# A change to a kernel

A Trainium2 kernel in Tile. Each change is traced through the code before it is run; then its result is given, and at the end why.

## The inputs

From the reference program:

~~~python
D_MODEL = 1024
BATCH = 1
SEQ = 512
DEPTH = 2
N_MIXERS = 2
N_A = (DEPTH + 1) // 2
N_B = DEPTH // 2
D_RNN = D_MODEL
LRU_BLOCKS = 16
LRU_BW = D_RNN // LRU_BLOCKS
LRU_CONV = 4
LRU_C = 8.0
RWKV_N = 64
RWKV_H = D_MODEL // RWKV_N
R_DECAY = 64
R_AAA = 64
R_GATE = 160
GN_EPS = 64e-5
D_FF = 3 * D_MODEL
FFN_CONV = 3
RMS_EPS = 1e-6
kernel_name = 'hybrid_rglru_rwkv7_convffn'
_drawn_inputs = setup_inputs
def setup_inputs(seed: int = 0) -> dict:
    key = jax.random.key(seed)
    ks = iter(jax.random.split(key, 48))
    f32 = jnp.float32
    nrm = lambda shape, scale: jax.random.normal(next(ks), shape, f32) * scale
    uni = lambda shape, lo, hi: jax.random.uniform(next(ks), shape, f32, lo, hi)
    d = D_MODEL
    u_a = uni((N_A, D_RNN), 0.9, 0.999)
    a_init = u_a ** (1.0 / LRU_C)
    return {
        'x': nrm((BATCH, SEQ, d), 1.0),
        'lru_norm': 1.0 + nrm((N_A, d), 0.02),
        'lru_w_in': nrm((N_A, d, 2 * D_RNN), d ** -0.5),
        'lru_b_in': nrm((N_A, 2 * D_RNN), 0.01),
        'lru_conv_w': nrm((N_A, LRU_CONV, D_RNN), LRU_CONV ** -0.5),
        'lru_conv_b': nrm((N_A, D_RNN), 0.01),
        'lru_gate_w': nrm((N_A, 2, LRU_BLOCKS, LRU_BW, LRU_BW), LRU_BW ** -0.5),
        'lru_gate_b': nrm((N_A, 2, LRU_BLOCKS, LRU_BW), 0.01),
        'lru_lambda': jnp.log(a_init) - jnp.log1p(-a_init),
        'lru_w_out': nrm((N_A, D_RNN, d), D_RNN ** -0.5),
        'lru_b_out': nrm((N_A, d), 0.01),
        'rwkv_norm': 1.0 + nrm((N_B, d), 0.02),
        'rwkv_mix': uni((N_B, 6, d), 0.0, 1.0),
        'rwkv_w_rkv': nrm((N_B, 3, d, d), d ** -0.5),
        'rwkv_w0': uni((N_B, d), -5.0, -1.0),
        'rwkv_w1': nrm((N_B, d, R_DECAY), d ** -0.5),
        'rwkv_w2': nrm((N_B, R_DECAY, d), 0.1 * R_DECAY ** -0.5),
        'rwkv_a0': nrm((N_B, d), 0.1),
        'rwkv_a1': nrm((N_B, d, R_AAA), d ** -0.5),
        'rwkv_a2': nrm((N_B, R_AAA, d), 0.1 * R_AAA ** -0.5),
        'rwkv_g1': nrm((N_B, d, R_GATE), d ** -0.5),
        'rwkv_g2': nrm((N_B, R_GATE, d), R_GATE ** -0.5),
        'rwkv_k_k': 0.85 + nrm((N_B, d), 0.05),
        'rwkv_k_a': 1.0 + nrm((N_B, d), 0.05),
        'rwkv_r_k': nrm((N_B, RWKV_H, RWKV_N), 0.1),
        'rwkv_ln_w': 1.0 + nrm((N_B, d), 0.02),
        'rwkv_ln_b': nrm((N_B, d), 0.01),
        'rwkv_w_out': nrm((N_B, d, d), d ** -0.5),
        'ffn_norm': 1.0 + nrm((DEPTH, d), 0.02),
        'ffn_w_up': nrm((DEPTH, d, 2 * D_FF), d ** -0.5),
        'ffn_conv_w': nrm((DEPTH, FFN_CONV, D_FF), FFN_CONV ** -0.5),
        'ffn_conv_b': nrm((DEPTH, D_FF), 0.01),
        'ffn_w_down': nrm((DEPTH, D_FF, d), D_FF ** -0.5),
        'final_norm': 1.0 + nrm((d,), 0.02),
    }
def setup_inputs(seed=0):
    import zlib
    import numpy as np
    out = dict(_drawn_inputs(seed))
    spreads = {}
    factors = {'lru_norm': 3.71,
     'lru_gate_b': 8.0,
     'lru_b_out': 16.467,
     'rwkv_norm': 3.418,
     'rwkv_w1': 8.0,
     'rwkv_w2': 8.0,
     'rwkv_a0': 2.97,
     'rwkv_a1': 3.14,
     'rwkv_a2': 3.123,
     'rwkv_k_k': 3.48,
     'rwkv_ln_w': 50.344,
     'rwkv_ln_b': 64.0,
     'ffn_conv_b': 28.751,
     'final_norm': 8.036,
     'ffn_norm': 8.0}
    for name, (base, spread) in spreads.items():
        noise = np.random.default_rng([zlib.crc32(name.encode()), seed]).standard_normal(out[name].shape)
        drawn = base * np.exp(spread * noise) if base else spread * noise
        out[name] = __import__('jax').numpy.asarray(drawn.astype(out[name].dtype))
    for name, factor in factors.items():
        out[name] = (out[name] * factor).astype(out[name].dtype)
    return out
~~~

## The kernel

This version passes the check below. Parts that the changes do not touch are left out, as marked.

~~~python
from contextlib import ExitStack
import concourse.bass as bass
import concourse.tile as tile
from concourse import mybir
from concourse.masks import make_identity
F32 = mybir.dt.float32
F32R = mybir.dt.float32r
AF = mybir.ActivationFunctionType
ALU = mybir.AluOpType
AX = mybir.AxisListType
PSUM = bass.MemoryType.PSUM
DRAM = bass.MemoryType.DRAM
P = 128
D = 1024
T = 512
KB = D // P
DFF = 3072
FB = DFF // P
C = 64
NC = T // C
EPS = 1e-6
GN_EPS = 64e-5
DECAY_C = 0.6065306597126334
N4 = 21
PARAMS = [
# ... lines 26 to 33 left out
class Kernel:
    def __init__(self, ctx, tc, I, out, upto=None):
        self.ctx, self.tc, self.nc, self.I, self.out, self.upto = ctx, tc, tc.nc, I, out, upto
    def mm3(self, ps, w, x, start, stop):
        nc = self.nc
        wh, wl = w
        xh, xl = x
        nc.tensor.matmul(ps, wh, xh, start=start, stop=False)
        nc.tensor.matmul(ps, wh, xl, start=False, stop=False)
        nc.tensor.matmul(ps, wl, xh, start=False, stop=stop)
    def push(self, task, lane=0):
        self.tasks[lane].append(task)
    def background(self, n, lane=0):
        tasks = self.tasks[lane]
        self.due[lane] += n
        while self.due[lane] >= 1:
            self.due[lane] -= 1
            while tasks and next(tasks[0], None) is None:
                tasks.pop(0)
    def drain(self):
        for lane, tasks in enumerate(self.tasks):
            while tasks:
                self.background(1, lane)
    def bank(self, name="ps"):
        return self.psum.tile([P, 512], F32, tag="bank", name=name, bufs=8)
    def b4(self, dt, shape, name):
        return self.xsp.tile([P] + list(shape), dt, tag="b4", name=name, bufs=N4)
    def pair(self, name):
        t = self.b4(F32R, (2, T), name)
        return t[:, 0], t[:, 1]
    def split(self, src, hi, lo, dve=False):
        (self.nc.vector.tensor_copy if dve else self.nc.scalar.copy)(hi, src)
        self.nc.vector.tensor_tensor(lo, src, hi.bitcast(F32), ALU.subtract)
    def plan_weights(self):
        I = self.I
        plan = []
        def add(w, r0, c0, k=2):
            plan.append((w[r0 : r0 + k * P, c0 : c0 + D // k].rearrange("(k p) c -> p k c", p=P), k))
        def full(w, groups, rows=8):
            for g in groups:
                for k in range(0, rows, 2):
                    add(w, k * P, g * 512)
        def ffn(l):
            up, dn = I["ffn_w_up"][l], I["ffn_w_down"][l]
            def gu(third):
                for sub in range(2):
                    for half in range(2):
                        for k in range(0, 8, 2):
                            add(up, k * P, half * DFF + third * 1024 + sub * 512)
            def dd(third):
                for g in range(2):
                    for k in range(0, 8, 2):
                        add(dn, third * 1024 + k * P, g * 512)
# ... lines 87 to 107 left out
    def weights_load(self, upto):
        while self.n_load < min(upto, len(self.plan)):
            i = self.n_load
            src, k = self.plan[i]
            raw = self.b4(F32, (k, D // k), f"raw{i}")
            self.nc.sync.dma_start(raw, src)
            self.loaded[i] = raw
            self.n_load += 1
    def weights_split(self, upto):
        while self.n_split < min(upto, len(self.plan)):
            i = self.n_split
            self.weights_load(i + 1)
            raw = self.loaded.pop(i)
            k = self.plan[i][1]
            hi = self.b4(F32R, (k, D // k), f"wh{i}")
            lo = self.b4(F32R, (k, D // k), f"wl{i}")
            self.split(raw, hi, lo)
            self.splitted[i] = (hi, lo)
            self.n_split += 1
    def next_weights(self):
        i = self.n_used
        self.weights_load(i + 3)
        self.weights_split(i + 2)
        self.n_used += 1
        return self.splitted.pop(i)
    def project_gen(self, xs, evac, nob=4, kb=8, kc=2, join=2):
        pss = [self.bank(f"acc{o}") for o in range(nob)]
        n = kb // kc
        for cs in [[c] for c in range(n - join)] + [list(range(max(n - join, 0), n))]:
            ws = [self.next_weights() for _ in cs]
            for o in range(nob):
                for c, (wh, wl) in zip(cs, ws):
                    for k in range(kc):
# ... lines 141 to 143 left out
                        if k % 2:
# ... lines 145 to 148 left out
                            yield c + 1 if last else c if half else 0
    def project(self, *args, after=None, rate=2, rate1=0, **kw):
        for c in self.project_gen(*args, **kw):
            self.background(rate)
            self.background(rate1, 1)
            if c and after:
                after(c - 1)
    def setup(self):
        self.tasks, self.due = ([], []), [0, 0]
        nc, tc, ctx = self.nc, self.tc, self.ctx
        self.const = ctx.enter_context(tc.tile_pool(name="const", bufs=1))
        self.psum = ctx.enter_context(tc.tile_pool(name="psum", bufs=1, space=PSUM))
        self.xsp = ctx.enter_context(tc.tile_pool(name="xsp", bufs=1))
        dram = ctx.enter_context(tc.tile_pool(name="dram", bufs=1, space=DRAM))
        self.xd = dram.tile([P, KB, T], F32, name="xd")
        self.tgd = dram.tile([160, T], F32, name="tgd")
        c = self.const
        self.x = c.tile([P, KB, T], F32, name="x")
        self.ident = c.tile([P, P], F32, name="ident")
        make_identity(nc, self.ident)
        self.inv_d = c.tile([P, 1], F32, name="inv_d")
        nc.vector.memset(self.inv_d, 1.0 / D)
        half = lambda i: slice(i * 64, i * 64 + 64)
        self.masks = ms = [c.tile([P, 2, C], F32, name=f"mask{q}") for q in range(2)]
        for q in range(2):
# ... lines 174 to 178 left out
        self.mhalf = c.tile([P, 1], F32, name="mhalf")
        nc.vector.memset(self.mhalf, -0.5)
        self.pv = c.tile([P, 4 * P], F32, name="pv")
# ... lines 182 to 187 left out
    def load_params(self):
        nc, I = self.nc, self.I
        raw = self.xsp.tile([P, 4, P], F32, tag="sq", name="pvraw", bufs=3)
# ... lines 191 to 203 left out
    def params_group(self, g):
        ps = self.bank("pvps")
        self.nc.tensor.transpose(ps[:, :P], self.pvraw[:, g, :], self.ident)
        self.nc.vector.tensor_copy(self.pv[:, g * P : (g + 1) * P], ps[:, :P])
    def params_rest(self):
        nc = self.nc
        for g in range(1, 4):
            self.params_group(g)
            yield 1
        self.om = self.const.tile([P, 48], F32, name="om")
        self.oka = self.const.tile([P, 8], F32, name="oka")
        self.nkk = self.const.tile([P, 8], F32, name="nkk")
        nc.vector.tensor_scalar(self.om, self.vec("rwkv_mix", 0, 48), -1.0, 1.0, ALU.mult, ALU.add)
        nc.vector.tensor_scalar(self.oka, self.vec("rwkv_k_a", 0, 8), -1.0, 1.0, ALU.mult, ALU.add)
        nc.vector.tensor_scalar(self.nkk, self.vec("rwkv_k_k", 0, 8), -1.0, None, ALU.mult)
        yield 1
    def vec(self, name, i, n=1):
        c = self.col[name] + i
        return self.pv[:, c : c + n]
    def norm_begin(self):
        self.sqacc = self.xsp.tile([P, T], F32, tag="sq", name="sqacc", bufs=3)
    def norm_block(self, cb, gain, room=None):
# ... lines 226 to 232 left out
        else:
            sq = self.xsp.tile([P, T], F32, tag="sq", name="sq", bufs=3)
# ... lines 235 to 237 left out
    def norm_end(self):
        nc = self.nc
        ps = self.bank("ssq")
        for b in range(4):
            nc.tensor.matmul(ps[:, b : b + 1], self.sqacc[:, b * P : (b + 1) * P], self.inv_d, start=True, stop=True)
        ms = self.xsp.tile([P, 4], F32, tag="ms", name="ms", bufs=2)
        nc.vector.tensor_scalar(ms, ps[:, :4], EPS, None, ALU.add)
        return self.inverse_root(ms)
    def inverse_root(self, ms):
        nc = self.nc
        rs = self.xsp.tile([P, 4], F32, tag="rs", name="rs", bufs=2)
        nc.gpsimd.tensor_tensor(rs, ms, self.mhalf.to_broadcast([P, 4]), ALU.pow)
        pb = self.bank("rbc")
        for b in range(4):
            nc.tensor.matmul(pb[:, b * P : (b + 1) * P], rs[:, b : b + 1].to_broadcast([P, P]), self.ident, start=True, stop=True)
        rb = self.xsp.tile([P, T], F32, tag="sq", name="rb", bufs=3)
        nc.scalar.copy(rb, pb)
        return rb
    def load_x(self):
# ... lines 257 to 259 left out
        ln = self.const.tile([P, 8], F32, name="ln")
        lnr = self.const.tile([8, P], F32, name="lnr")
# ... lines 262 to 267 left out
        ps = self.bank("lnps")
        nc.tensor.transpose(ps[:, :8], lnr, self.ident[0:8, 0:8])
        nc.vector.tensor_copy(ln, ps[:, :8])
        self.ssq = self.const.tile([P, 4, 4], F32, name="ssq4")
        xs = []
        def block(cb):
            ps = self.bank("xT")
            for b in range(4):
                nc.tensor.transpose(ps[:, b * P : (b + 1) * P], xin[cb // 2][:, b, cb % 2 * P : cb % 2 * P + P], self.ident)
            hi, lo = self.pair(f"xs{cb}")
            nc.scalar.mul(hi, ps, ln[:, cb : cb + 1])
            nc.vector.scalar_tensor_tensor(lo, ps, ln[:, cb : cb + 1], hi.bitcast(F32), ALU.mult, ALU.subtract)
            xs.append((hi, lo))
            nc.vector.tensor_copy(self.x[:, cb, :], ps)
        def squares(i):
            for b in range(4):
                sq = self.xsp.tile([P, 256], F32, tag="sq", name="sqin", bufs=3)
                self.tc.keep_in_program_order(nc.scalar.activation(sq, xin[i][:, b, :], AF.Square, accum_out=self.ssq[:, b, i : i + 1]))
        return xs, block, squares
    def lru(self):
        nc, tc, I = self.nc, self.tc, self.I
        xs, block, squares = self.load_x()
        with tc.tile_pool(name="lru", bufs=1) as pool:
            def t(tag, bufs, dt=F32, n=T):
                return pool.tile([P, n], dt, tag=tag, name=tag, bufs=bufs)
# ... lines 293 to 297 left out
            gh = pool.tile([P, 2, 8, P], F32R, name="gh")
            gl = pool.tile([P, 2, 8, P], F32R, name="gl")
            nsp, sp, hsp, cb2, nb = (pool.tile([P, 8], F32, name=n) for n in ("nsp8", "sp8", "hsp8", "cb2", "nb"))
            graws = []
            def gate_weights():
                lam = self.vec("lru_lambda", 0, 8)
                y, s, s2 = (pool.tile([P, 8], F32, name=n) for n in ("spy", "sps", "sps2"))
# ... lines 305 to 342 left out
            def first(c):
# ... lines 344 to 351 left out
                elif c == 2:
                    ms = self.xsp.tile([P, 4], F32, tag="ms", name="ms", bufs=2)
# ... lines 354 to 356 left out
            def take(b, ps):
                u = us[b] = t("u", 4, n=T + 3)
                nc.vector.tensor_copy(u[:, 0:3], nb[:, b : b + 1].to_broadcast([P, 3]))
                nc.vector.tensor_tensor(u[:, 3:], ps, rbs[0], ALU.mult)
            def gates(b):
                u = us.pop(b)
                xr = t("xr", 3)
                cw = lambda j: self.vec("lru_conv_w", j * 8 + b)
                nc.vector.tensor_scalar(xr, u[:, 0:T], cw(0), cb2[:, b : b + 1], ALU.mult, ALU.add)
                for j in range(1, 4):
# ... lines 367 to 384 left out
            def recur(bs):
                for b in bs:
                    nc.scalar.activation(st[b][2], st[b][2], AF.Sqrt)
                    nc.vector.tensor_tensor(st[b][1], st[b][1], st[b][2], ALU.mult)
                    yield 1
                for b in bs:
                    r, i, th = st[b]
                    nc.scalar.activation(r, r, AF.Exp, scale=nsp[:, b : b + 1])
                    nc.vector.scalar_tensor_tensor(i, r, 1.0, i, ALU.add, ALU.mult)
                    nc.vector.tensor_tensor_scan(i, r, i, 0.0, ALU.mult, ALU.add)
                    yield 1
            outs = {}
            yn = {}
            def branch(b, ps):
                yn[b] = t("yn", 4)
                nc.vector.tensor_tensor(yn[b], ps, rbs[0], ALU.mult)
            def gated(bs):
# ... lines 402 to 404 left out
                for b in bs:
# ... lines 406 to 409 left out
                    else:
                        ox = pool.tile([P, 2, T], F32R, tag="out", name="out", bufs=4)
# ... lines 412 to 415 left out
            for g in range(2):
                self.project(xs, lambda o, ps: take(g * 4 + o, ps), after=None if g else first, rate=1.5 if g else 1, join=2 if g else 1)
                for b in range(4):
                    self.push(gates(g * 4 + b))
                self.push(recur(range(g * 4, g * 4 + 4)))
            for g in range(2):
                self.project(xs, lambda o, ps: branch(g * 4 + o, ps), rate=1.6)
                self.push(gated(range(g * 4, g * 4 + 4)))
            xs2 = {}
            self.norm_begin()
            def fin(b, ps):
                xb = self.x[:, b, :]
                nc.vector.scalar_tensor_tensor(xb, ps, self.vec("lru_b_out", b), xb, ALU.add, ALU.add)
                xs2[b] = self.norm_block(b, self.vec("ffn_norm", b))
            for g in range(2):
                self.project(outs, lambda o, ps: fin(g * 4 + o, ps))
        return xs2
    def ffn(self, l, xs, finish, after=None):
        nc, tc = self.nc, self.tc
        last = l == 1
        with tc.tile_pool(name=f"ffn{l}", bufs=1) as pool:
            def t(tag, bufs, dt=F32, n=T):
                return pool.tile([P, n], dt, tag=tag, name=tag, bufs=bufs)
            rbs = []
            gpads = [pool.tile([P, T + 2], F32, name=f"gpad{i}") for i in range(2)]
# ... lines 441 to 443 left out
            if last:
                xtok = pool.tile([P, 4, D], F32, name="xtok")
            def by_tokens():
                for b in range(4):
                    for h in range(2):
                        ps = self.bank("xtk")
                        for j in range(4):
                            nc.tensor.transpose(ps[:, j * P : (j + 1) * P], self.x[:, h * 4 + j, b * P : (b + 1) * P], self.ident)
                        nc.scalar.copy(xtok[:, b, h * 512 : (h + 1) * 512], ps)
                        yield 1
            def start(c):
                if c == 1:
                    rbs.append(self.norm_end())
                    if last:
                        self.push(by_tokens())
            def gate_up(third):
                hid = []
                for sub in range(2):
                    ges = {}
                    def gate(o, ps):
                        fb = third * 8 + sub * 4 + o
                        gp = gpads[fb % 2]
                        nc.vector.tensor_tensor(gp[:, 2:], ps, rbs[0], ALU.mult)
                        cv = t("cv", 2)
                        cw = lambda j: self.vec(f"ffn_conv_w{l}", j * FB + fb)
                        nc.scalar.activation(cv, gp[:, 0:T], AF.Identity, bias=self.vec(f"ffn_conv_b{l}", fb), scale=cw(0))
                        for j in range(1, 3):
                            nc.vector.scalar_tensor_tensor(cv, gp[:, j : j + T], cw(j), cv, ALU.mult, ALU.add)
                        ges[o] = t("ge", 5)
                        nc.scalar.activation(ges[o], cv, AF.Gelu_apprx_tanh)
                    def up(o, ps):
                        un = t("un", 2)
                        nc.vector.tensor_tensor(un, ps, rbs[0], ALU.mult)
                        nc.vector.tensor_tensor(un, un, ges[o], ALU.mult)
                        if third == 1 and o % 2:
                            hh, hl = self.pair("hid")
                        else:
                            hx = pool.tile([P, 2, T], F32R, tag="hid", name="hid", bufs=12)
                            hh, hl = hx[:, 0], hx[:, 1]
                        self.split(un, hh, hl)
                        hid.append((hh, hl))
                    self.project(xs, gate, after=None if rbs else start, rate=0.5)
                    self.project(xs, up, rate=0.5)
                return hid
            def down(third, hid):
                final = third == 2
                for g in range(2):
# ... lines 491 to 511 left out
                    else:
                        def ev(o, ps):
                            b = g * 4 + o
                            xb = self.x[:, b, :]
                            nc.vector.tensor_tensor(xb, xb, ps, ALU.add)
                            if final:
                                finish(b, t)
                        self.project(hid, ev)
            h0 = gate_up(0)
            h1 = gate_up(1)
# ... lines 522 to 528 left out
            if not last:
                after()
    def lora_weights(self):
        nc, I = self.nc, self.I
        self.lora = {}
        def rows(name):
            return I[name][0].rearrange("(k p) c -> p k c", p=P)
        def scaled(t, raw, vec, i, n):
            v = vec[:, i * 8 : i * 8 + 8].unsqueeze(2).to_broadcast([P, KB, n])
            nc.vector.tensor_tensor(t, raw, v, ALU.mult)
# ... lines 539 to 570 left out
    def rwkv(self):
        nc, tc = self.nc, self.tc
        x = self.x
        with tc.tile_pool(name="rbig", bufs=1) as big:
            PC = big.tile([P, KB, NC], F32, name="PC")
            selk = big.tile([P, KB, 8], F32, name="selk")
            early = [big.tile([P, 2, 2, T], F32R, tag=f"LT{i}", name=f"early{i}", bufs=1) for i in range(2)]
            again = lambda name, *shape, dt=F32: big.tile([P] + list(shape), dt, tag=name, name=name, bufs=1)
            self.LT = lambda i: again(f"LT{i}", 32, C)
            with tc.tile_pool(name="rl", bufs=1) as pool:
                AR, BK = ([again(f"{part}{i}", 4, 4, 4 * C) for i in range(2)] for part in ("AR", "BK"))
                mk, mr = self.rwkv_lora_k(pool, AR, BK, early)
            LTs = {}
            with tc.tile_pool(name="rk", bufs=1) as pool:
                mv = self.rwkv_krv(pool, mk, mr, AR, BK, PC, selk, LTs)
            with tc.tile_pool(name="rch", bufs=1) as pool:
                return self.rwkv_chunks(pool, mv, AR, BK, PC, selk, LTs, again)
    def mix(self, i, cb, at=None, late=False, dve=False):
        nc, h = self.nc, self.x
        mt = self.xsp.tile([P, T], F32, tag="sq", name="mt", bufs=3)
# ... lines 591 to 597 left out
        nc.vector.scalar_tensor_tensor(mt[:, 1:], h[:, cb, : T - 1], self.vec("rwkv_mix", i * 8 + cb), mt[:, 1:], ALU.mult, ALU.add)
        hi, lo = at or self.pair("mix")
        self.split(mt, hi, lo, dve)
        return hi, lo
    def mixes(self, i, out):
        for cb in range(len(out), KB):
            out.append(self.mix(i, cb, late=True, dve=i == 0))
            yield 1
    @staticmethod
    def inner(t, b):
        return t[b // 4][:, b % 4, :, C : 3 * C].rearrange("p c (q t) -> p c q t", t=C)
    @staticmethod
    def outer(t, b):
        return t[b // 4][:, b % 4].rearrange("p c (q t) -> p c q t", t=C)[:, :, 0::3, :]
    @staticmethod
    def bytok(t):
        return t.rearrange("p (c q t) -> p c q t", q=2, t=C)
    def rwkv_lora(self, xs):
        nc = self.nc
        self.drain()
        L = self.lora
        w = lambda key, cb: (L[key][0][:, cb, :], L[key][1][:, cb, :])
        ps = {}
        self.mk, rbs = [], []
        def first(*keys):
            for key in keys:
                ps[key] = self.bank("l" + key)
            for cb in range(KB):
                for key in keys:
                    self.mm3(ps[key][0:64] if key == "g2" else ps[key], w(key, cb), xs[cb], cb == 0, cb == KB - 1)
                if cb == 3 and not rbs:
                    rbs.append(self.norm_end())
        def mixes(n):
            for cb in range(len(self.mk), n):
                nc.vector.scalar_tensor_tensor(self.x[:, cb, :], self.x[:, cb, :], self.vec("rwkv_norm", cb), rbs[0], ALU.mult, ALU.mult)
                self.mk.append(self.mix(1, cb))
        first("wa0", "wa1")
        mixes(4)
        first("g0", "g1")
        mixes(7)
        first("g2")
        rb = rbs[0]
        self.first = ps, rb
    def rwkv_lora_k(self, pool, AR, BK, early):
        nc, I = self.nc, self.I
        (ps, rb), mk = self.first, self.mk
        def shifted(cur, old, name):
            f = pool.tile([P, T], F32, tag="lf", name=name, bufs=2)
            g = pool.tile([P, T + 1], F32, tag="lo", name=name, bufs=1)
            nc.vector.memset(g[:, 0:1], 0.0)
            nc.vector.tensor_tensor(g[:, 1:], old, rb, ALU.mult)
            nc.vector.tensor_tensor(f, cur, rb, ALU.mult)
            nc.vector.tensor_tensor(f, f, g[:, 0:T], ALU.add)
            return f
        tw, ta = pool.tile([P, T], F32R, name="tw"), pool.tile([P, T], F32R, name="ta")
        f = shifted(ps["wa0"], ps["wa1"], "lwa")
        nc.scalar.activation(f[0:64, :], f[0:64, :], AF.Tanh)
        nc.scalar.copy(ta[64:128, :], f[64:128, :])
        nc.vector.tensor_tensor(ta[0:64, :], f[64:128, :], ta[64:128, :].bitcast(F32), ALU.subtract)
        nc.scalar.copy(tw[0:64, :], f[0:64, :])
        nc.vector.tensor_tensor(tw[64:128, :], f[0:64, :], tw[0:64, :].bitcast(F32), ALU.subtract)
        nc.vector.scalar_tensor_tensor(self.x[:, 7, :], self.x[:, 7, :], self.vec("rwkv_norm", 7), rb, ALU.mult, ALU.mult)
        mk.append(self.mix(1, 7))
        def gate():
            f1 = shifted(ps["g0"], ps["g1"], "lg")
            nc.scalar.activation(f1, f1, AF.Sigmoid)
            nc.sync.dma_start(self.tgd[0:P, :], f1)
            yield 1
            f2 = pool.tile([P, T], F32, tag="lf", name="lf2", bufs=2)[0:64]
            f3 = pool.tile([P, T + 1], F32, tag="lo", name="lf3", bufs=1)[0:32]
            nc.vector.tensor_tensor(f2, ps["g2"][0:64, :], rb[0:64], ALU.mult)
            nc.vector.memset(f3[:, 0:1], 0.0)
            nc.scalar.copy(f3[:, 1:], f2[32:64, :])
            nc.vector.tensor_tensor(f2[0:32], f2[0:32], f3[:, 0:T], ALU.add)
            nc.scalar.activation(f2[0:32], f2[0:32], AF.Sigmoid)
            nc.sync.dma_start(self.tgd[P:160, :], f2[0:32])
            yield 1
        def second():
            keep = pool.tile([P, 2, C], F32, name="keep")
            nc.vector.memset(keep, 1.0)
            nc.vector.memset(keep[:, :, 0:1], 0.0)
            kp = keep.rearrange("p q t -> p (q t)")
            ws = []
            for name, r in (("w2", 0), ("a2", 64)):
                raw = self.b4(F32, (D,), "l2raw")
                nc.sync.dma_start(raw[0:64, :], I["rwkv_" + name][0])
                nc.sync.dma_start(raw[64:128, :], I["rwkv_" + name][0])
                hi, lo = self.b4(F32R, (D,), "l2h"), self.b4(F32R, (D,), "l2l")
                nc.scalar.copy(hi, raw)
                nc.vector.tensor_tensor(lo[r : r + 64, :], raw[r : r + 64, :], hi[r : r + 64, :].bitcast(F32), ALU.subtract)
                ws.append((hi, lo))
                yield 1
            for _ in range(4):
                yield 1
            for b in range(KB):
                s = slice(b * P, (b + 1) * P)
                ps = self.bank("l2w")
                nc.tensor.matmul(ps, ws[0][0][:, s], tw, start=True, stop=False)
                nc.tensor.matmul(ps, ws[0][1][0:64, s], tw[0:64, :], start=False, stop=True)
                sg = pool.tile([P, T], F32, tag="sg", name="sg", bufs=2)
                nc.scalar.activation(sg, ps, AF.Sigmoid, bias=self.vec("rwkv_w0", b))
                yield 1
                for c in range(4):
                    nc.vector.tensor_tensor_scan(AR[b // 4][:, b % 4, c, C : 3 * C], kp, sg[:, c * P : (c + 1) * P], 0.0, ALU.mult, ALU.add)
                ps = self.bank("l2a")
                nc.tensor.matmul(ps, ws[1][0][:, s], ta, start=True, stop=False)
                nc.tensor.matmul(ps, ws[1][1][64:128, s], ta[64:128, :], start=False, stop=True)
                nc.scalar.activation(self.inner(BK, b), self.bytok(ps), AF.Sigmoid, bias=self.vec("rwkv_a0", b))
                yield 1
        self.push(second())
        mr = []
        def rest():
            for cb in range(4):
                v = early[cb // 2]
                mr.append(self.mix(0, cb, (v[:, cb % 2, 0], v[:, cb % 2, 1])))
                yield 1
        self.push(rest())
        self.push(gate())
        self.project(mk, lambda o, ps: nc.scalar.copy(self.outer(BK, o), self.bytok(ps)))
        self.drain()
        return mk, mr
    def rwkv_krv(self, pool, mk, mr, AR, BK, PC, selk, LTs):
        nc = self.nc
        def t(tag, bufs):
            return pool.tile([P, T], F32, tag=tag, name=tag, bufs=bufs)
        sel = pool.tile([P, 4, 8], F32, name="sel")
        nkk = pool.tile([P, KB, 8], F32, name="nkk")
        for m in (sel, selk, nkk):
            nc.gpsimd.memset(m, 0.0)
        for e in range(2):
            hb = slice(e * 64, e * 64 + 64)
            for b in range(4):
                nc.gpsimd.memset(sel[hb, b, 2 * b + e : 2 * b + e + 1], 1.0)
            for b in range(KB):
                c = 2 * (b % 4) + e
                nc.gpsimd.tensor_copy(selk[hb, b, c : c + 1], self.vec("rwkv_r_k", b)[hb])
                nc.gpsimd.tensor_copy(nkk[hb, b, c : c + 1], self.nkk[hb, b : b + 1])
        back = self.b4(F32, (KB, P), "back")
        for b in range(KB):
            psb = self.bank("back")
            nc.tensor.transpose(psb[0:8, 0:P], nkk[:, b, :], self.ident)
            nc.scalar.copy(back[0:8, b, :], psb[0:8, 0:P])
        ppads = [pool.tile([P, NC, C + 1], F32, name=f"ppad{i}") for i in range(2)]
        for pp in ppads:
            nc.vector.memset(pp[:, :, 0:1], 1.0)
        bytok = self.bytok
        def prepare(g):
            ssq = self.bank("ssq")
            for b in range(4):
                sq = t("tmp", 2)
                nc.scalar.activation(bytok(sq), self.outer(BK, g * 4 + b), AF.Square, scale=self.vec("rwkv_k_k", g * 4 + b))
                yield 1
                nc.tensor.matmul(ssq[0:8, :], sel[:, b, :], sq, start=b == 0, stop=b == 3)
            ss = t("tmp", 2)[0:8]
            nc.scalar.copy(ss, ssq[0:8])
            yield 1
            pt = self.bank("sst")
            for c in range(4):
                nc.tensor.transpose(pt[:, c * 8 : c * 8 + 8], ss[:, c * P : (c + 1) * P], self.ident[0:8, 0:8])
            n8 = pool.tile([P, 32], F32, tag="n8", name="n8", bufs=1)
            nc.vector.tensor_scalar(n8, pt[:, 0:32], 1e-24, None, ALU.max)
            nc.vector.reciprocal(n8, n8)
            yield 1
            pr = self.bank("rec")
            for c in range(4):
                nc.tensor.transpose(pr[0:8, c * P : (c + 1) * P], n8[:, c * 8 : c * 8 + 8], self.ident)
            rec = self.b4(F32, (T,), "rec")[0:8]
            nc.scalar.copy(rec, pr[0:8])
            for j in range(4):
                b = g * 4 + j
                pad = ppads[b % 2]
                pp = pad.rearrange("p (c q) t -> p c q t", q=2)
                Lc, rr, a, ko = self.inner(AR, b), self.outer(AR, b), self.inner(BK, b), self.outer(BK, b)
                pinv, fac, kp, kk = t("pinv", 2), t("fac", 1), t("kp", 1), t("tmp", 2)
                nc.scalar.activation(bytok(pinv), Lc, AF.Exp, scale=DECAY_C)
                if g == 0:
                    nc.vector.tensor_scalar(bytok(fac), a, self.vec("rwkv_k_a", b), self.oka[:, b : b + 1], ALU.mult, ALU.add)
                else:
                    nc.scalar.activation(bytok(fac), a, AF.Identity, bias=self.oka[:, b : b + 1], scale=self.vec("rwkv_k_a", b))
                nc.scalar.activation(pp[:, :, :, 1:], Lc, AF.Exp, scale=-DECAY_C)
                yield 1
                pb = self.bank("knb")
                nc.tensor.matmul(pb, back[0:8, b, :], rec, start=True, stop=True)
                (nc.scalar.copy if g else nc.vector.tensor_copy)(rr, pp[:, :, :, 1:])
                nc.vector.tensor_tensor(bytok(kp), ko, bytok(pinv), ALU.mult)
                nc.vector.scalar_tensor_tensor(a, a, self.vec("rwkv_k_k", b), bytok(kp), ALU.mult, ALU.mult)
                yield 1
                nc.vector.tensor_tensor(bytok(kk), ko, bytok(pb), ALU.mult)
                nc.vector.tensor_tensor(ko, bytok(kp), bytok(fac), ALU.mult)
                nc.vector.tensor_tensor(Lc, bytok(kk), pp[:, :, :, 0:C], ALU.mult)
                nc.scalar.copy(PC[:, b, :], pad[:, :, C])
                yield 1
        def ev_r(b, ps):
            rr = self.outer(AR, b)
            nc.vector.tensor_tensor(rr, bytok(ps), rr, ALU.mult)
        def trail(i, out, first):
            gen = self.mixes(i, out)
            return lambda c: [next(gen, None) for _ in range(first if c == 0 else 2)]
        self.push(prepare(0))
        mv = []
        self.project(mk, lambda o, ps: nc.scalar.copy(self.outer(BK, 4 + o), bytok(ps)), after=trail(0, mr, 4), rate=1)
        self.push(prepare(1))
        self.push(self.solve(0, AR, BK, LTs), 1)
        self.project(mr, lambda o, ps: ev_r(o, ps), rate=1.2, rate1=0.8)
        self.project(mr, lambda o, ps: ev_r(4 + o, ps), after=trail(2, mv, 2), rate=1.2, rate1=1.4)
        self.tasks[0].extend(self.tasks[1])
        self.tasks[1].clear()
        return mv
    def project_tokens(self, xs, evac):
        nc = self.nc
        pss = [self.bank(f"acc{o}").rearrange("p (e n) -> p e n", e=2) for o in range(2)]
        for c in range(2):
            wh, wl = self.next_weights()
            for b in range(4):
                s = slice(b * P, (b + 1) * P)
                ps = pss[b // 2][:, b % 2, :]
                for k in range(4):
                    kk = c * 4 + k
                    hh, hl = xs[kk]
                    nc.tensor.matmul(ps, hh[:, s], wh[:, k, :], start=kk + b % 2 == 0, stop=False)
                    nc.tensor.matmul(ps, hl[:, s], wh[:, k, :], start=False, stop=False)
                    nc.tensor.matmul(ps, hh[:, s], wl[:, k, :], start=False, stop=kk == 7 and b % 2 == 1)
                    if k % 2:
                        if kk == 7 and b % 2:
                            evac(b // 2, pss[b // 2])
                        yield 1
    def solve(self, H, AR, BK, LTs):
        nc = self.nc
        half = lambda i: slice(i * 64, i * 64 + 64)
        O = self.b4(F32, (32, 32), "O")
        D0 = self.b4(F32, (32, 32), "D0")
        by = lambda t, c, h: t.rearrange("p (c i h) t -> p c i h t", c=4, h=2)[:, c : c + 2, :, h, :]
        for c in range(0, 4, 2):
            for h in range(2):
                pv = self.bank("aab").rearrange("p (c i t) -> p c i t", c=2, t=C)
                for i in range(8):
                    for q in range(2):
                        w = slice((1 + q) * C, (2 + q) * C)
                        o = (half(h), i % 4, c + i // 4, w)
                        nc.tensor.matmul(pv[half(1 - q), i // 4, i % 4, :], BK[H][o], AR[H][o], start=True, stop=True, tile_position=(h * 64, 64 - q * 64))
                    if i % 4 == 3:
                        yield 1
                nc.scalar.copy(by(D0, c, h), pv[:, :, :, 0:32])
                for e in range(2):
                    lo, hi = slice(e * 64, e * 64 + 32), slice(e * 64 + 32, e * 64 + 64)
                    nc.scalar.copy(by(D0, c, h)[hi], pv[hi, :, :, 32:64])
                    nc.vector.tensor_copy(by(O, c, h)[lo], pv[lo, :, :, 32:64])
                yield 1
        A = self.b4(F32, (32, 32), "A")
        nc.vector.transpose(A, D0.rearrange("p u t -> p t u"))
        X = self.b4(F32, (32, 32), "X")
        nc.gpsimd.memset(X, 1.0)
        nc.gpsimd.affine_select(X, X, [[1, 32], [-1, 32]], ALU.is_equal, 0.0, base=0, channel_multiplier=0)
        for s in range(31):
            n, j = 31 - s, s + 1
            tmp = self.xsp.tile([P, T], F32, tag="sq", name="tmp", bufs=3)
            w = tmp[:, : n * j].rearrange("p (n j) -> p n j", j=j)
            nc.vector.tensor_tensor(w, A[:, s + 1 :, s : s + 1].to_broadcast([P, n, j]),
                                    X[:, s : s + 1, 0:j].to_broadcast([P, n, j]), ALU.mult)
            nc.vector.tensor_tensor(X[:, s + 1 :, 0:j], X[:, s + 1 :, 0:j], w, ALU.add)
            yield 1
        LT = LTs[H] = self.LT(H)
        nc.vector.transpose(LT[:, :, 0:32].rearrange("p u t -> p t u"), X)
        xn = self.b4(F32, (32, 32), "XN")
        nc.vector.transpose(xn.rearrange("p u s -> p s u"), X.rearrange("p t s -> p s t"))
        yield 1
        for q in range(2):
            hi = slice(q * 64 + 32, q * 64 + 64)
            nc.scalar.copy(LT[hi, :, 32:64], LT[hi, :, 0:32])
            nc.gpsimd.memset(LT[hi, :, 0:32], 0.0)
        yield 1
        m1 = self.b4(F32, (32, 32), "M1")
        for q in range(2):
            lo, hi = slice(q * 64, q * 64 + 32), slice(q * 64 + 32, q * 64 + 64)
            for g in range(2):
                us = slice(g * 16, g * 16 + 16)
                pv = self.bank("m1p").rearrange("p (u s) -> p u s", s=32)
                for u in range(16):
                    nc.tensor.matmul(pv[hi, u, :], O[lo, g * 16 + u, :], xn[lo, g * 16 + u, :], start=True, stop=True,
                                     tile_position=(q * 64, q * 64 + 32))
                nc.scalar.copy(m1[hi, us, :], pv[hi])
                yield 1
        for q in range(2):
            lo, hi = slice(q * 64, q * 64 + 32), slice(q * 64 + 32, q * 64 + 64)
            for g in range(2):
                us = slice(g * 16, g * 16 + 16)
                pv = self.bank("ltp").rearrange("p (u s) -> p u s", s=32)
                for u in range(16):
                    nc.tensor.matmul(pv[lo, u, :], m1[hi, g * 16 + u, :], LT[hi, g * 16 + u, 32:64], start=True, stop=True,
                                     tile_position=(q * 64 + 32, q * 64))
                nc.scalar.copy(LT[lo, us, 32:64], pv[lo])
                yield 1
    def rwkv_chunks(self, pool, mv, AR, BK, PC, selk, LTs, again):
        nc, I = self.nc, self.I
        V = self.x.rearrange("p k t -> p (k t)").rearrange("p (c n) -> p c n", c=4)
        half = lambda i: slice(i * 64, i * 64 + 64)
        states = [pool.tile([P, 4, P], F32, name=f"state{i}") for i in range(2)]
        for s in states:
            nc.gpsimd.memset(s, 0.0)
        lnws = []
        four = lambda ps: ps.rearrange("p (i t) -> p i t", t=P)
        sets, ytok = {}, {}
        bons = [pool.tile([P, 4, 8], F32, name=f"bon{i}") for i in range(2)]
        def tokens(g):
            n = g * 256
            return self.project_tokens(mv, lambda e, ps: nc.scalar.copy(V[:, 2 * e : 2 * e + 2, n : n + 256], ps))
        def load_lnw(H):
            t = pool.tile([P, 8, C], F32, tag="lnw", name="lnw", bufs=1)
            nc.sync.dma_start(t.rearrange("p b i -> p (b i)"), I["rwkv_ln_w"][0, H * 512 : H * 512 + 512].unsqueeze(0).to_broadcast([P, 512]))
            lnws.append(t)
        def where(n):
            H, c = n // NC, n % NC
            return H, c, c // 2, c % 2
        def prep_begin(n):
            M, tu = self.b4(F32, (2, 4, P), "M"), self.b4(F32, (2, 4, P), "tu")
            sets[n] = (M, tu[:, 0], tu[:, 1])
        def prep_s(n, h):
            H, c, c2, q = where(n)
            M = sets[n][0]
            ch = slice(q * P, (q + 1) * P)
            ps = four(self.bank("s"))
            for i in range(4):
                nc.tensor.matmul(ps[:, i, :], BK[H][half(h), i, c2, ch], AR[H][half(h), i, c2, ch], start=True, stop=True,
                                 tile_position=(h * 64, 0))
            mask = self.masks[q].rearrange("p z t -> p (z t)").unsqueeze(1).to_broadcast([P, 4, P])
            nc.vector.tensor_tensor(M[:, h], ps, mask, ALU.mult)
        def prep_t(n):
            H, c, c2, q = where(n)
            M, tok, uv = sets[n]
            ch = slice(q * P, (q + 1) * P)
            pt = four(self.bank("tr"))
            for i in range(4):
                nc.tensor.transpose(pt[:, i, :], BK[H][:, i, c2, ch], self.ident)
            nc.scalar.copy(tok, pt)
            nc.scalar.copy(uv[half(q)], V[half(q), c2, H * 512 : H * 512 + 512].rearrange("p (i t) -> p i t", t=P))
        def fill(i):
            for lane in range(2):
                self.background(self.fills[lane][i], lane)
        def step(n):
            H, c, c2, q = where(n)
            ch = slice(q * P, (q + 1) * P)
            M, tok, uv = sets.pop(n)
            kh, bh = half(q), half(1 - q)
            S, Sn = states[c % 2], states[1 - c % 2]
            more = n + 1 < 2 * NC
            pe = four(self.bank("pe"))
            for i in range(4):
                for h in range(2):
                    nc.tensor.matmul(pe[:, i, half(h)], M[kh, h, i, :], uv[kh, i, half(h)], start=i + h == 0,
                                     stop=c == 0 and i + h == 4, tile_position=(q * 64, 0))
            if c:
                for i in range(4):
                    nc.tensor.matmul(pe[:, i, :], AR[H][:, i, c2, ch], S[:, i, :], start=False, stop=i == 3)
            e1 = pool.tile([P, 4, P], F32, tag="e1", name="e1", bufs=2)
            nc.scalar.copy(e1, pe)
            if more:
                prep_begin(n + 1)
                prep_s(n + 1, 0)
            fill(0)
            pu = four(self.bank("pu"))
            for i in range(4):
                for h in range(2):
                    nc.tensor.matmul(pu[bh, i, half(h)], LTs[H][bh, c2 * 8 + i * 2 + h, :], e1[bh, i, half(h)], start=True, stop=True,
                                     tile_position=(64 - q * 64, 64 - q * 64))
            nc.scalar.copy(uv[bh], pu[bh])
            if more:
                prep_s(n + 1, 1)
                prep_t(n + 1)
            fill(1)
            if c < NC - 1:
                pd = four(self.bank("pd"))
                for i in range(4):
                    nc.tensor.matmul(pd[:, i, :], tok[:, i, :], uv[:, i, :], start=True, stop=True)
                for h in range(2):
                    s, p = Sn[half(h), :, half(h)], pd[half(h), :, half(h)]
                    w = PC[half(h), H * 4 : H * 4 + 4, c : c + 1].to_broadcast([64, 4, C])
                    if c:
                        nc.vector.tensor_tensor(s, p, S[half(h), :, half(h)], ALU.add)
                        nc.vector.tensor_tensor(s, s, w, ALU.mult)
                    else:
                        nc.vector.tensor_tensor(s, p, w, ALU.mult)
            py = four(self.bank("py"))
            for i in range(4):
                for h in range(2):
                    nc.tensor.matmul(py[kh, i, half(h)], M[bh, h, i, q * 64 : q * 64 + 64], uv[bh, i, half(h)], start=True, stop=True,
                                     tile_position=(64 - q * 64, q * 64))
            if q == 0:
                ytok[H, c2] = pool.tile([P, 4, P], F32, tag="ytok", name="ytok", bufs=3)
            nc.vector.tensor_tensor(ytok[H, c2][kh], py[kh], e1[kh], ALU.add)
            fill(2)
        def tail(H, c2):
            y = ytok[H, c2].rearrange("p b (h i) -> p (b h) i", h=2)
            wide = lambda ap: ap.unsqueeze(2).to_broadcast([P, 8, C])
            sm = lambda name: self.xsp.tile([P, 8, C], F32, tag="sq", name=name, bufs=3)
            mu, var = (pool.tile([P, 8], F32, tag=k, name=k, bufs=2) for k in ("mu", "var"))
            nc.vector.tensor_reduce(mu, y, AX.X, ALU.add)
            nc.vector.scalar_tensor_tensor(y, wide(mu), -1.0 / C, y, ALU.mult, ALU.add)
            sq = sm("ysq")
            nc.scalar.activation(sq, y, AF.Square)
            vv = V[:, c2, H * 512 : H * 512 + 512].rearrange("p (b i) -> p b i", i=C)
            bv = sm("bv")
            nc.gpsimd.tensor_tensor(bv, vv, wide(bons[H][:, c2, :]), ALU.mult)
            nc.vector.tensor_reduce(var, sq, AX.X, ALU.add)
            nc.vector.tensor_scalar(var, var, 1.0 / C, GN_EPS, ALU.mult, ALU.add)
# ... lines 1002 to 1017 left out
        def bonus(H):
            pn = self.bank("bon")
            for i in range(4):
                b = H * 4 + i
                pr = self.xsp.tile([P, T], F32, tag="sq", name="pr", bufs=3)
                nc.vector.tensor_tensor(self.bytok(pr), self.outer(AR, b), self.outer(BK, b), ALU.mult)
                yield 1
                nc.tensor.matmul(pn[0:8, :], selk[:, b, :], pr, start=i == 0, stop=i == 3)
            bt = self.xsp.tile([P, T], F32, tag="sq", name="bt", bufs=3)
            nc.scalar.copy(bt[0:8, :], pn[0:8, :])
            yield 1
            pt = self.bank("bont")
            for c in range(4):
                nc.tensor.transpose(pt[:, c * 8 : c * 8 + 8], bt[0:8, c * P : (c + 1) * P], self.ident[0:8, 0:8])
            nc.scalar.copy(bons[H], pt[:, 0:32].rearrange("p (c h) -> p c h", h=8))
            yield 1
        def gate_weights():
# ... lines 1035 to 1046 left out
            ts = self.b4(F32R, (T,), "tgs2")[0:64]
            nc.scalar.copy(ts, tg2[0:64])
            nc.vector.tensor_tensor(ts[32:64], tg2[32:64], ts[32:64].bitcast(F32), ALU.subtract)
            g2.extend([tgs, ts])
# ... lines 1051 to 1056 left out
        def gate_mm(b):
            tgs, ts, (ah, al), (bh, bl) = g2
            s = slice(b * P, (b + 1) * P)
            ps = self.bank("pgt")
            self.mm3(ps, (ah[:, s], al[:, s]), tgs, True, False)
            nc.tensor.matmul(ps, bh[0:64, s], ts, start=False, stop=False)
            nc.tensor.matmul(ps, bl[0:32, s], ts[0:32, :], start=False, stop=True)
            return ps
        def gate_mul(b, ps):
            yb = self.xsp.tile([P, T], F32, tag="sq", name="yg", bufs=3)
            nc.vector.tensor_tensor(yb.rearrange("p (c t) -> p c t", c=4), y[:, b], ps.rearrange("p (c t) -> p c t", c=4), ALU.mult)
            if b % 4 == 0:
                yv.append(again(f"BK{b // 4}", 4, 2, T, dt=F32R))
            ys[b] = yv[-1][:, b % 4, 0], yv[-1][:, b % 4, 1]
            self.split(yb, *ys[b])
        def first_half():
            for b in range(4):
                gate_mul(b, gate_mm(b))
                yield 1
            nc.sync.dma_start(xr, self.xd)
            xs = [ys[b] for b in range(4)]
            def ev(b, ps):
                nc.vector.tensor_tensor(xr[:, b, :], xr[:, b, :], ps, ALU.add)
            for g in range(4):
                yield from self.project_gen(xs, lambda o, ps: ev(g * 2 + o, ps), 2, 4, 4)
        N = 2 * NC
        load_lnw(0)
# ... lines 1084 to 1096 left out
        self.push(bonus(0))
        self.push(self.solve(1, AR, BK, LTs))
        self.push(bonus(1))
        self.push(gate_weights())
# ... lines 1101 to 1130 left out
        def fin(b, ps):
            nc.vector.tensor_tensor(self.x[:, b, :], xr[:, b, :], ps, ALU.add)
            xs[b] = self.norm_block(b, self.vec("ffn_norm", 8 + b))
        yb = [ys[4 + b] for b in range(4)]
        for g in range(4):
            self.project(yb, lambda o, ps: fin(g * 2 + o, ps), 2, 4, 4)
        return xs
    def dump(self):
        self.nc.sync.dma_start(self.out, self.x)
    def run(self):
# ... lines 1141 to 1147 left out
        def spill(b, t):
            nc.sync.dma_start(self.xd[:, b, :], self.x[:, b, :])
            if b < 4:
                w = t("hid", 12, F32R, 2 * T)
                room = w[:, 0:T], w[:, T:]
            else:
                tag, n = (("ge", 5), ("ge", 5), ("cv", 2), ("un", 2))[b - 4]
                room = t(tag, n, F32R), t(tag, n, F32R)
            hs.append(self.norm_block(b, self.vec("rwkv_norm", b), room))
        self.ffn(0, xs, spill, lambda: self.rwkv_lora(hs))
        if self.upto == "ffn0":
            return self.dump()
# ... lines 1160 to 1163 left out
        def finish(b, g, xt, pool):
            if not fgs:
                fgs.append(pool.tile([P, D], F32, name="fg"))
                nc.gpsimd.dma_start(fgs[0], self.I["final_norm"].unsqueeze(0).to_broadcast([P, D]))
                fgs.append(pool.tile([P, 4, 4], F32, name="fss"))
            fg, ss = fgs[0], fgs[1][:, b]
            half = lambda t, i: t[:, i * 512 : (i + 1) * 512]
            sq = self.xsp.tile([P, T], F32, tag="sq", name="fsq", bufs=3)
            nc.scalar.activation(sq, half(xt, g), AF.Square, accum_out=ss[:, g : g + 1])
# ... lines 1173 to 1181 left out
def hybrid_kernel(tc, I, out, upto=None):
    with ExitStack() as ctx:
        Kernel(ctx, tc, I, out, upto).run()
_INS = ["x", "lru_norm", "lru_w_in", "lru_b_in", "lru_conv_w", "lru_conv_b", "lru_gate_w", "lru_gate_b", "lru_lambda",
# ... lines 1186 to 1188 left out
def kernel(**inputs):
# ... lines 1190 to 1194 left out
    for name in _INS:
        a = _np.ascontiguousarray(inputs[name])
        arrays[f"in_{name}_dram"] = a
        aps[name] = nc.dram_tensor(f"in_{name}_dram", a.shape, mybir.dt.from_np(a.dtype), kind="ExternalInput").ap()
    out = nc.dram_tensor("out_0_dram", (1, T, D), F32, kind="ExternalOutput").ap()
# ... lines 1200 to 1204 left out
~~~

## The check

Each version is built for the chip and then run in the instruction-level simulator with its race detector on. The run must end, and the outputs must be finite and agree with the reference within bounds. A version can fail by a data race, a semaphore race, a deadlock, NaN or inf, wrong values, a read of memory that it has not written, or a refusal by the build. The simulator fills memory that was never written with NaN and refuses most reads of bytes that still belong to an earlier tile. Tile gives a tile its slot at its first write; tiles of one tag take their slots in the order in which the code first writes them, while other ready work may be reordered; a deadlock over slots is found when the kernel is built.

## Change 1, to the kernel above

~~~diff
--- before.py
+++ after.py
@@ -798,7 +798,7 @@
         self.project(mk, lambda o, ps: nc.scalar.copy(self.outer(BK, 4 + o), bytok(ps)), after=trail(0, mr, 4), rate=1)
         self.push(prepare(1))
         self.push(self.solve(0, AR, BK, LTs), 1)
-        self.project(mr, lambda o, ps: ev_r(o, ps), rate=1.2, rate1=0.8)
+        self.project(mr, lambda o, ps: ev_r(o, ps), rate=1.2, rate1=1.6)
         self.project(mr, lambda o, ps: ev_r(4 + o, ps), after=trail(2, mv, 2), rate=1.2, rate1=1.4)
         self.tasks[0].extend(self.tasks[1])
         self.tasks[1].clear()
~~~

### Trace

1. There is one hunk. In `rwkv_krv`, the first `self.project(mr, ...)` goes from `rate1=0.8` to `rate1=1.6`. No buffer, tag, shape or semaphore is named. What changes is how early lane 1, which holds only `solve(0, ...)`, is emitted relative to lane 0 and the projection.

2. What does one lane step do? `background` adds `n` to `due[lane]`, and each whole unit advances the head generator by one yield. `project` calls `background(rate)` first and `background(rate1, 1)` second. Before this call every `rate1` is 0 and lane 1 is empty in each `drain`, so `due[1]` is 0 on entry.

3. Number of steps in one projection: `nob=4, kb=8, kc=2` gives n=4, and the chunk lists are [0], [1], [2,3]. The yield sits under `if k % 2`, so it fires once per (o, c), making 16 yields. Lines of `project_gen` are left out, but the indentation of the printed yield supports this.

4. Yields in `prepare(0)`: four in the squares loop, one after `ss`, one after `n8`, then three for each of four j, so 6 + 12 = 18. The `mk` projection at `rate=1` supplies 16. It therefore stops at the first yield of j=3 (b=3). Step 17 remains (`pb`, `rr`, `kp`, and `a` updated), as does step 18 (`kk`, `ko`, `nc.vector.tensor_tensor(Lc, bytok(kk), pp[:, :, :, 0:C], ALU.mult)`, `PC`).

5. Carry in `due[0]`: 1.6 over 32 yields in `lru` leaves about 0.2, and the other printed rates add whole numbers per projection. Left-out calls could alter it. At 0.2, the first `mr` trip has 1.4 and takes one step.

6. Old version. Trip 1: lane 0 does step 17, and lane 1 has 0.8 and does nothing. Trip 2: lane 0 does step 18, then lane 1 has 1.6 and emits the first piece of `solve`. Block 3 is finished just before it is read.

7. New version. Trip 1: lane 0 does step 17, then lane 1 has 1.6 and emits the first piece of `solve`. Trip 2: lane 0 does step 18, then lane 1 has 2.2 and takes two pieces. Does the first piece touch block 3?

8. It runs c=0, h=0, i=0..3, up to `if i % 4 == 3: yield 1`. Its operand is `o = (half(h), i % 4, c + i // 4, w)` with w = 64:128 and 128:192. At i=3 it reads `AR[0][0:64, 3, 0, w]`, exactly the `inner` view that `Lc` names for b=3. The `BK` side was updated in step 17; the `AR` side was not. So the read comes before its intended write.

9. Does Tile restore the intended order? Dependencies follow program order, so the later write of `Lc` becomes a write after this read and waits for it. That removes a race but fixes the old value. The bytes are initialised: `tensor_tensor_scan` wrote the running sums of `sg` there. No unwritten read follows.

10. Do new interleavings exhaust slots? The tag `bank` has eight: four accumulators, plus at most a few short-lived ones, each evacuated by printed code. `b4` has 21; some allocation lines are left out, so its total cannot be formed. Nothing printed gives a cycle.

11. Later pieces: i=4..7 and h=1 follow step 18, so they see the finished `Lc`. The damage is one head (block 3, h=0) in chunks 0 and 1.

12. Size of the wrong values. Correct `Lc` is `kk` times decay, where `kk` carries the reciprocal of the squared norm, so the products are moderate. The stale `Lc` is a positive running sum, near 0.08 per token: about 2.5 at token 32 and 4 around token 50. `BK` holds a·k_k·k/decay with k_k near 2.96 and k near 3, so roughly 5 or more per channel. Over 64 channels the products reach tens in the first diagonal block and hundreds in the second.

13. `solve` then runs 31 steps of `X[:, s+1:, 0:j] += A * X`. Factors of 100 to 300 over 31 steps give 1e62 to 1e76, beyond fp32's about 3e38. Even the first block, with factors near 4t, multiplies to about 1e52. Inf arises, and opposite infinities then add to NaN. `X` goes through `LT` and `xn` into the chunk matmuls and thence the output.

14. Forecast: the stale read of block 3's `Lc` is fixed by emission order on every schedule. Non-finite values should appear inside the inverse before any comparison; finite wrong values are the runner-up if growth is less than estimated. A pass would need a left-out rate to leave `due[0]` at 0.8 or more.

Verdict before the run: it produces NaN or inf (chance of passing: 5 in 100).

### Result

The version produced NaN or inf.

~~~text
NonfiniteError: tmp_5258 has 24 nonfinite elements, 0.09765625%
~~~

## Trying a fix

Steps 7 to 9 found this fault; step 13 its growth. `tmp` is the product tile in `solve`, and 24 nonfinite elements at 0.09765625% mean 24576 in all, 128 by 192. A repair can emit `prepare(0)` whole before `solve(0, ...)`; draining ahead of both pushes does so at any rate.

~~~diff
--- before.py
+++ after.py
@@ -797,4 +797,5 @@
         mv = []
         self.project(mk, lambda o, ps: nc.scalar.copy(self.outer(BK, 4 + o), bytok(ps)), after=trail(0, mr, 4), rate=1)
+        self.drain()
         self.push(prepare(1))
         self.push(self.solve(0, AR, BK, LTs), 1)
~~~

Block 3's `Lc` is now written before any read by `solve`, whatever `due` holds. The new rate brings the `LT` write, step 44 of `solve`, into the second `mr` projection: 25.6 + 1.4 * 14 reaches 44 at trip 14, while `early[0]` is last read in trips 1 to 4. The tag `b4` grows tighter there, but pending matmuls can free its slots without later tiles. A pass is likely; a slot deadlock is the remaining risk. Chance of passing: 86 in 100.

The patched version passed the check.

The run confirms that emitting `prepare(0)` whole before `solve(0, ...)` is enough; the patched version was not run on a chip. The patch cures the fault and keeps `rate1=1.6`. It gives up the interleaving, in the emitted order, of the last two steps of `prepare(0)` with the first `mr` trips. A few leading yields in `solve` could also serve, though only for given rates. The forecast's trip counts lean on left-out `project_gen` lines.

## Why change 1 failed

The deciding rule, from the code and Tile's notes, is that dependencies follow the order traced: a write traced after a read waits for that read, and the read takes the older bytes. Before the change, `rate1=0.8` left the first `mr` trip without a lane 1 piece, which was all that kept `solve` behind `prepare(0)`. A chip would run the same ordered stale read and be harmed.

The trace in hindsight. Steps 4 to 8 decided it, and they hold. The result settles step 14's doubt whether growth reaches overflow: it does, inside the 31-step loop. Step 3 leaned on left-out `project_gen` lines, and step 5's carry of 0.2 on left-out calls; the patched version does not depend on that carry. The magnitudes in steps 12 and 13 were estimates; the run confirms only that a product became nonfinite. Step 10 left the `b4` total open; the build reached simulation, and the patched version passed with the new `rate1`.

To carry over. When a change alters the rate or the order of interleaved Python generators, count yields against advances and check that each consumer piece is emitted after the producer pieces whose results it reads, because Tile keeps the emitted order between a read and a write of the same bytes even when it is the wrong one.
